# A change to a kernel

A Trainium2 kernel in Tile. Each change is traced through the code before it is run; then its result is given, and at the end why.

## The inputs

From the reference program:

~~~python
D_MODEL = 1024
BATCH = 1
SEQ = 1024
DEPTH = 1
ATT_HEADS = 8
ATT_KV_HEADS = 2
ATT_HEAD_DIM = 64
ATT_GROUP = ATT_HEADS // ATT_KV_HEADS
ATT_Q_DIM = ATT_HEADS * ATT_HEAD_DIM
ATT_KV_DIM = ATT_KV_HEADS * ATT_HEAD_DIM
WINDOW = 128
ATT_BLOCK = 128
ROPE_DIM = ATT_HEAD_DIM // 4
ROPE_THETA = 500000.0
GLA_HEADS = 4
GLA_KEY_DIM = D_MODEL // 2
GLA_VAL_DIM = D_MODEL
GLA_DK = GLA_KEY_DIM // GLA_HEADS
GLA_DV = GLA_VAL_DIM // GLA_HEADS
GLA_GATE_RANK = 16
GLA_GATE_NORM = 16.0
GLA_CHUNK = 64
N_EXPERTS = 16
EXPERT_FF = D_MODEL
CAPACITY_FACTOR = 2
PLE_DIM = 256
EPS = 1e-6
IN_SIZES = (ATT_Q_DIM, ATT_KV_DIM, ATT_KV_DIM,
            GLA_KEY_DIM, GLA_KEY_DIM, GLA_VAL_DIM, GLA_VAL_DIM,
            GLA_GATE_RANK, GLA_GATE_RANK, D_MODEL, D_MODEL)
IN_DIM = ATT_Q_DIM + 2 * ATT_KV_DIM + 2 * GLA_KEY_DIM + 2 * GLA_VAL_DIM + 2 * GLA_GATE_RANK + 2 * D_MODEL
kernel_name = "hybrid_swa_gla_ecmoe_block"
_drawn_inputs = setup_inputs
def setup_inputs(seed: int = 0) -> dict:
    key = jax.random.key(seed)
    ks = jax.random.split(key, 32)
    f32 = jnp.float32
    L, D = DEPTH, D_MODEL
    def w(k, shape, fan_in):
        return jax.random.normal(k, shape, f32) * (fan_in ** -0.5)
    def gain(k, shape):
        return 1.0 + 0.1 * jax.random.normal(k, shape, f32)
    x = jax.random.normal(ks[0], (BATCH, SEQ, D), f32)
    p = jax.random.normal(ks[1], (L, BATCH, SEQ, PLE_DIM), f32)
    offsets = jax.random.randint(ks[2], (BATCH, 1), 0, 1024, dtype=jnp.int32)
    positions = jnp.arange(SEQ, dtype=jnp.int32)[None, :] + offsets
    return {
        "x": x,
        "p": p,
        "positions": positions,
        "norm_mix": gain(ks[3], (L, D)),
        "w_in": w(ks[4], (L, D, IN_DIM), D),
        "gla_gate_up_fwd": w(ks[5], (L, GLA_GATE_RANK, GLA_KEY_DIM), GLA_GATE_RANK),
        "gla_gate_bias_fwd": 1.0 + 0.5 * jax.random.normal(ks[6], (L, GLA_KEY_DIM), f32),
        "gla_gate_up_bwd": w(ks[7], (L, GLA_GATE_RANK, GLA_KEY_DIM), GLA_GATE_RANK),
        "gla_gate_bias_bwd": 1.0 + 0.5 * jax.random.normal(ks[8], (L, GLA_KEY_DIM), f32),
        "attn_sink": 0.5 * jax.random.normal(ks[9], (L, ATT_HEADS), f32),
        "gla_norm": gain(ks[10], (L, GLA_VAL_DIM)),
        "w_branch_attn": w(ks[11], (L, ATT_Q_DIM, D), ATT_Q_DIM),
        "w_branch_gla": w(ks[12], (L, GLA_VAL_DIM, D), GLA_VAL_DIM),
        "w_out": w(ks[13], (L, D, D), D),
        "norm_ffn": gain(ks[14], (L, D)),
        "w_router": w(ks[15], (L, D, N_EXPERTS), D),
        "w_exp_gate": w(ks[16], (L, N_EXPERTS, D, EXPERT_FF), D),
        "w_exp_up": w(ks[17], (L, N_EXPERTS, D, EXPERT_FF), D),
        "w_exp_down": w(ks[18], (L, N_EXPERTS, EXPERT_FF, D), EXPERT_FF),
        "norm_ple": gain(ks[19], (L, D)),
        "w_ple_gate": w(ks[20], (L, D, D), D),
        "w_ple": w(ks[21], (L, PLE_DIM, D), PLE_DIM),
        "norm_final": gain(ks[22], (D,)),
    }
def setup_inputs(seed=0):
    import zlib
    import numpy as np
    out = dict(_drawn_inputs(seed))
    spreads = {}
    factors = {'attn_sink': 8.0, 'norm_ple': 3.221}
    for name, (base, spread) in spreads.items():
        noise = np.random.default_rng([zlib.crc32(name.encode()), seed]).standard_normal(out[name].shape)
        drawn = base * np.exp(spread * noise) if base else spread * noise
        out[name] = __import__('jax').numpy.asarray(drawn.astype(out[name].dtype))
    for name, factor in factors.items():
        out[name] = (out[name] * factor).astype(out[name].dtype)
    return out
~~~

## The kernel

This version passes the check below. Parts that the changes do not touch are left out, as marked.

~~~python
import math
from contextlib import ExitStack
import concourse.bass as bass
import concourse.tile as tile
from concourse import mybir
from concourse._compat import with_exitstack
F32 = mybir.dt.float32
F32R = mybir.dt.float32r
BF16 = mybir.dt.bfloat16
I32 = mybir.dt.int32
U8 = mybir.dt.uint8
AF = mybir.ActivationFunctionType
ALU = mybir.AluOpType
PSUM = bass.MemoryType.PSUM
DRAM = bass.MemoryType.DRAM
X = mybir.AxisListType.X
T = 1024
NT = 8
D = 1024
KC = 8
EPS = 1e-6
NE = 16
INV_FREQ = [float(500000.0 ** (-i / 8.0)) for i in range(8)]
C_QA, C_KA, C_QG, C_KG, C_VG, C_RG, C_Z, C_GA, C_GG = 0, 512, 768, 1280, 1792, 2816, 3840, 3872, 4896
# ... lines 25 to 31 left out
):
# ... lines 33 to 37 left out
    norm_ple, w_pg, w_ple = norm_ple[0], w_pg[0], w_ple[0]
    out = out[0]
    def pool(name, bufs=1, side=None, space=None):
        kw = {}
        if side:
            kw["side"] = side
        if space is not None:
            kw["space"] = space
        if space != DRAM:
            kw["reuse_waits"] = "tile"
        return tc.tile_pool(name=name, bufs=bufs, **kw)
    def dump(name, ap):
        if dbg is not None and name in dbg:
            nc.sync.dma_start(dbg[name], ap)
    const = ctx.enter_context(pool("const"))
    small = ctx.enter_context(pool("small", bufs=3))
    dram = ctx.enter_context(pool("dram", space=DRAM))
    ps = ctx.enter_context(pool("ps", bufs=2, space=PSUM))
    wraw = ctx.enter_context(pool("wraw", bufs=2))
    BUFS = {"mm": 2, "tr": 2, "a": 2, "b": 2}
    def bank(tag="mm"):
        return ps.tile([128, 512], F32, tag=tag, name="ps_" + tag, bufs=BUFS[tag])
    def bcast_row(ap1d, n):
        return bass.AP(tensor=ap1d.tensor, offset=ap1d.offset, ap=[[0, 128], [1, n]])
    def split(hi, lo, src, eng=nc.vector):
        return nc.scalar.copy(hi, src), eng.tensor_sub(lo, src, hi)
    def mm3(out_ps, sh, sl, mh, ml, start, stop):
        nc.tensor.matmul(out_ps, sh, mh, start=start, stop=False)
        nc.tensor.matmul(out_ps, sh, ml, start=False, stop=False)
        nc.tensor.matmul(out_ps, sl, mh, start=False, stop=stop)
    def rstd_of(ssum, n, n_col=1, sp=None):
        sp = sp or small
        eng = nc.vector
        shape = [128, n_col]
        v = sp.tile(shape, F32, name=f"rs_v{n_col}")
        eng.tensor_scalar(v, ssum, 1.0 / n, EPS, op0=ALU.mult, op1=ALU.add)
        y = sp.tile(shape, F32, name=f"rs_y{n_col}")
        t = sp.tile(shape, F32, name=f"rs_t{n_col}")
        eng.tensor_scalar(t.bitcast(I32), v.bitcast(I32), 1, None, op0=ALU.logical_shift_right)
# ... lines 77 to 89 left out
    ident = const.tile([128, 128], F32, name="ident")
# ... lines 91 to 93 left out
    warm = const.tile([128, 1], F32, name="warm")
    nc.vector.memset(warm, 0.0)
    nc.scalar.activation(warm, warm, AF.Sin)
    zero = const.tile([128, 512], BF16, name="zero")
    nc.vector.memset(zero, 0.0)
    def keep_warm(n, cols):
        for _ in range(n):
            nc.tensor.matmul(bank("b")[:, 0:cols], zero[:, 0:128], zero[:, 0:cols], start=True, stop=True)
# ... lines 102 to 104 left out
    aT_h = aT_pool.tile([128, KC, T], F32R, name="aT_h")
    aT_l = aT_pool.tile([128, KC, T], F32R, name="aT_l")
    sT = ExitStack()
    tmpc = sT.enter_context(pool("tmpc"))
    gst = tmpc.tile([32, 128], F32, name="gst")
# ... lines 110 to 114 left out
    posi = tmpc.tile([8, 128], I32, name="posi")
    nc.scalar.dma_start(posi, positions.rearrange("(c p) -> c p", p=128))
    sinkb = const.tile([128, 8], F32, name="sinkb")
    nc.scalar.dma_start(sinkb, bcast_row(sink, 8))
    posf = tmpc.tile([8, 128], F32, name="posf")
# ... lines 120 to 123 left out
    cols = const.tile([128, 40], F32, name="cols")
    nc.vector.tensor_copy(cols, pt[:, 0:40])
    gnorm, nfcol, plcol, posc = cols[:, 0:8], cols[:, 16:24], cols[:, 24:32], cols[:, 32:40]
    cosT = const.tile([128, 8, 8], F32, name="cosT")
    sinT = const.tile([128, 8, 8], F32, name="sinT")
    jp = tmpc.tile([128, 128], I32, name="jp")
    nc.gpsimd.iota(jp, pattern=[[1, 128]], base=0, channel_multiplier=-1)
    bmask = const.tile([128, 128], U8, name="bmask")
    nc.vector.tensor_scalar(bmask, jp, 0.0, None, op0=ALU.is_lt)
    tri = const.tile([128, 128], BF16, name="tri")
    nc.vector.tensor_scalar(tri, jp, 0.0, None, op0=ALU.is_ge)
    ones = const.tile([128, 128], BF16, name="ones")
    nc.gpsimd.memset(ones, 1.0)
    iot = const.tile([128, 128], BF16, name="iot")
    nc.gpsimd.iota(iot, pattern=[[1, 128]], base=1, channel_multiplier=0, allow_small_or_imprecise_dtypes=True)
    tok = const.tile([128, NT, 2], BF16, name="tok")
    nc.gpsimd.iota(tok[:, :, 0], pattern=[[128, NT]], base=0, channel_multiplier=0, allow_small_or_imprecise_dtypes=True)
    nc.gpsimd.iota(tok[:, :, 1], pattern=[[0, NT]], base=0, channel_multiplier=1, allow_small_or_imprecise_dtypes=True)
    posT = const.tile([128, NT, NE], BF16, name="posT")
    sT.close()
    whl = ctx.enter_context(pool("whl", bufs=4))
    def piece(loads, kc=KC, n=256, hl=None, cuts=1, eng=nc.vector):
        raw = wraw.tile([128, kc, n], F32, tag="raw", name="raw")
        h, l = [(hl or whl).tile([128, kc, n], F32R, tag=x if hl else "hi", name=x) for x in ("wh", "wl")]
        for i in range(cuts):
            ks = slice(i * kc // cuts, (i + 1) * kc // cuts)
            for c0, ap in loads:
                nc.sync.dma_start(raw[:, ks, c0:c0 + ap.shape[1]], ap.rearrange("(c p) n -> p c n", p=128)[:, ks])
        for i in range(cuts):
            ks = slice(i * kc // cuts, (i + 1) * kc // cuts)
            split(h[:, ks], l[:, ks], raw[:, ks], eng)
        return h, l
    def proj_tok(ps_ap, w, t, c0, n):
        tt = slice(t * 128, (t + 1) * 128)
        for k in range(KC):
            mm3(ps_ap, aT_h[:, k, tt], aT_l[:, k, tt], w[0][:, k, c0:c0 + n], w[1][:, k, c0:c0 + n],
                k == 0, k == KC - 1)
    def proj_T(ps_ap, w, half, c0, src=None, nk=KC):
        sh, sl = src or (aT_h, aT_l)
        tt = slice(half * 512, half * 512 + 512)
        for k in range(nk):
            mm3(ps_ap, w[0][:, k, c0:c0 + 128], w[1][:, k, c0:c0 + 128], sh[:, k, tt], sl[:, k, tt],
                k == 0, k == nk - 1)
    sZ = ExitStack()
    zp = sZ.enter_context(pool("zp"))
    em = zp.tile([128, 4, 2, 8], F32, name="em")
    sg_d = dram.tile([2, D, T], F32, name="sg_d")
    m1_d = dram.tile([D, T], F32, name="m1_d")
    oT_d = dram.tile([D, T], F32, name="oT_d")
    b_d = dram.tile([4, 4, 128, 512], F32, name="b_d")
    def gate_piece(g, q):
        base = (C_GA, C_GG)[g]
        return piece([(0, w_in[:, base + q * 256: base + (q + 1) * 256])])
# ... lines 177 to 194 left out
    new_sg = lambda: gp.tile([128, 2, 512], F32, tag="sgr", name="sgr", bufs=2)
    kT_h = atA.tile([128, 2, T], F32R, name="kT_h", bufs=1)
    kT_l = atA.tile([128, T], F32R, name="kT_l", bufs=1)
    va = atA.tile([128, NT, 128], F32, name="va", bufs=1)
    identb = atA.tile([128, 128], BF16, name="identb", bufs=1)
    nc.vector.tensor_copy(identb, ident)
    amask = atA.tile([128, 2, 128], BF16, name="amask", bufs=1)
# ... lines 202 to 206 left out
    nsink = atA.tile([128, 8], F32, name="nsink", bufs=1)
    nc.vector.tensor_scalar(nsink, sinkb, -1.0, None, op0=ALU.mult)
    def rope(dst, t, nh, pre):
        v = dst.rearrange("p (h d) -> p h d", d=64)
        t1, t2 = v[:, :, 0:8], v[:, :, 8:16]
        cs = cosT[:, t].unsqueeze(1).to_broadcast([128, nh, 8])
        sn = sinT[:, t].unsqueeze(1).to_broadcast([128, nh, 8])
        tm = [atA.tile([128, nh, 8], F32, name=f"{pre}{i}", bufs=1) for i in range(4)]
        nc.vector.tensor_tensor(tm[0], t1, cs, op=ALU.mult)
        nc.vector.tensor_tensor(tm[1], t2, sn, op=ALU.mult)
        nc.vector.tensor_tensor(tm[2], t2, cs, op=ALU.mult)
        nc.vector.tensor_tensor(tm[3], t1, sn, op=ALU.mult)
        nc.vector.tensor_sub(t1, tm[0], tm[1])
        nc.vector.tensor_add(t2, tm[2], tm[3])
    def kv_tile(t):
        pq = bank("mm")
        proj_tok(pq[:, 0:256], w_kv, t, 0, 256)
        nc.vector.tensor_copy(va[:, t], pq[:, 128:256])
        kt = atA.tile([128, 128], F32, name="kt", bufs=1)
        nc.scalar.copy(kt, pq[:, 0:128])
        rope(kt, t, 2, "rk")
        return kt
    def k_turned(t, kt):
        pt = bank("a")
        tt = slice(t * 128, (t + 1) * 128)
        nc.tensor.transpose(pt[:, 0:128], kt, ident)
        for g in range(2):
            r, o = [slice(i * 64, i * 64 + 64) for i in (g, 1 - g)]
            nc.scalar.copy(kT_h[r, g, tt], pt[r, 0:128])
            nc.gpsimd.tensor_copy(kT_h[o, g, tt], kT_h[r, g, tt])
            nc.vector.tensor_sub(kT_l[r, tt], pt[r, 0:128], kT_h[r, g, tt])
    qts, qT, w_q = [], {}, []
    def q_proj(t):
        qt = qtp.tile([128, 512], F32, name="qt")
        pq = bank("b")
        for g in range(2):
            proj_tok(pq[:, g * 256:(g + 1) * 256], w_q[g], t, 0, 256)
        nc.scalar.copy(qt.rearrange("p (c g d) -> p g c d", g=2, d=64),
                       pq.rearrange("p (g c d) -> p g c d", g=2, d=64))
        rope(qt, t, 8, "rq")
        qts.append(qt)
    with pool("wqp") as wqp, pool("pro", bufs=2) as pro, pool("pro1") as pro1:
        nmix = gp.tile([128, D], F32, tag="sgr", name="nmix", bufs=2)
        ss = pro1.tile([128, NT], F32, name="ssx")
        xts = []
        def load_x(t):
            xt = pro.tile([128, D], F32, name="xt", bufs=4)
            nc.sync.dma_start(xt, x[t * 128:(t + 1) * 128])
            xts.append(xt)
# ... lines 256 to 264 left out
        def norm_tile(t):
            if t + 4 < NT:
                load_x(t + 4)
            if t in (0, 1, 2, 4, 6):
                grp = range(t, t + (2 if t > 1 else 1))
                for u in grp:
                    junk = pro.tile([128, D], F32, name="a")
# ... lines 272 to 275 left out
            a = pro.tile([128, D], F32, name="a")
# ... lines 277 to 284 left out
        def rotary():
            invf = pro1.tile([128, 8], F32, name="invf")
            for i in range(8):
                nc.vector.memset(invf[:, i:i + 1], INV_FREQ[i])
            ang = pro1.tile([128, 8, 8], F32, name="ang")
            nrd = pro1.tile([128, 8, 8], F32, name="nrd")
            nc.vector.tensor_tensor(ang, posc.unsqueeze(2).to_broadcast([128, 8, 8]),
                                    invf.unsqueeze(1).to_broadcast([128, 8, 8]), op=ALU.mult)
            MAGIC = 12582912.0
# ... lines 294 to 316 left out
    zT = zu.tile([128, T], F32R, name="zT")
    U = zu.tile([128, 2, 512], F32R, name="U")
    def z_proj():
        with pool("zw") as zw:
            wz = zw.tile([128, KC, 128], F32, name="wz")
# ... lines 322 to 325 left out
            wz_h = zw.tile([128, KC, 128], F32R, name="wz_h")
            wz_l = zw.tile([128, KC, 128], F32R, name="wz_l")
# ... lines 328 to 335 left out
            U0 = zw.tile([128, 2, 512], F32, name="U0")
# ... lines 337 to 343 left out
            ul = zw.tile([128, 2, 512], F32, name="ul")
            nc.vector.tensor_sub(ul, U0, U)
            pidx = zw.tile([128, 1], I32, name="pidx")
            nc.gpsimd.iota(pidx, pattern=[[0, 1]], base=0, channel_multiplier=1)
            lowm = zw.tile([128, 1], F32, name="lowm")
            nc.vector.tensor_scalar(lowm, pidx, 97.0, None, op0=ALU.is_equal)
            him = zw.tile([128, 1], F32, name="him")
# ... lines 351 to 357 left out
    with pool("lp") as lp:
        one = lp.tile([128, 128], F32, name="one")
        nc.gpsimd.memset(one, 1.0)
        for h in range(4):
            if h in (1, 3):
                gate_proj(0, h // 2 + 1, new_sg)
            lt = lp.tile([128, 4, 512], F32, name="lt", bufs=2)
            lm = lp.tile([128, 4, 512], F32, name="lm", bufs=2)
# ... lines 366 to 374 left out
            mid = small.tile([128, 4, 2, 2], F32, name="mid")
# ... lines 376 to 392 left out
    def q_tile(t):
        pt = bank("tr")
        for c in range(4):
            nc.tensor.transpose(pt[:, c * 128:(c + 1) * 128], qts[t][:, c * 128:(c + 1) * 128], ident)
        qhl = ap2.tile([128, 2, 4, 128], F32R, name="qT")
        pt = pt.rearrange("p (c t) -> p c t", c=4)
        for g in range(2):
            r, o = [slice(i * 64, i * 64 + 64) for i in (g, 1 - g)]
            nc.scalar.copy(qhl[r, g], pt[r])
            nc.vector.tensor_sub(qhl[o, g], pt[r], qhl[r, g])
        qT[t] = qhl
    atT = {}
    def attn_block(b):
        lo_b, hi_b = max(0, b - 1), min(NT - 1, b + 1)
        nk = hi_b - lo_b + 1
        if b % 4 == 0:
            atT[b // 4] = (ap2.tile([128, 4, 512], F32R, name="atT_h", bufs=1),
                           ap2.tile([128, 4, 512], F32R, name="atT_l", bufs=1))
# ... lines 411 to 415 left out
        for cp in range(2):
            cs = slice(2 * cp, 2 * cp + 2)
            sm = [[ap2.tile([128, 384], F32, name="sm", bufs=6) for _ in range(2)] for _ in range(2)]
            nmx = small.tile([128, 2, 2], F32, name="nmx")
            den = small.tile([128, 2, 2], F32, name="den")
# ... lines 421 to 439 left out
            es = small.tile([128, 2, 2], F32, name="es")
            nc.vector.tensor_add(es, sinks[0][:, :, cs], nmx)
            nc.scalar.activation(es, es, AF.Exp)
            rd = small.tile([128, 2, 2], F32, name="rd")
# ... lines 444 to 450 left out
            for j in range(nk):
# ... lines 452 to 456 left out
                pT = ap2.tile([128, 512], F32, name="PT", bufs=3)
# ... lines 458 to 464 left out
    def m1_half(half, q):
        wba_v = w_ba.rearrange("(g c d) n -> g d c n", g=2, d=64)
        hs = slice(half * 512, half * 512 + 512)
        raw = wraw.tile([128, 4, 512], F32, tag="raw", name="raw")
        for g in range(2):
            nc.sync.dma_start(raw[g * 64:(g + 1) * 64], wba_v[g][:, :, q * 512:(q + 1) * 512])
        wh, wl = [whl.tile([128, 4, 512], F32R, tag="hi", name=x) for x in ("wh", "wl")]
        split(wh, wl, raw)
        for c2 in range(2):
            sg = gp.tile([128, 2, 512], F32, tag="sgr", name="sgr", bufs=2)
            rows = slice(q * 512 + c2 * 256, q * 512 + c2 * 256 + 256)
            nc.sync.dma_start(sg, sg_d[0, rows, hs].rearrange("(c p) t -> p c t", p=128))
            for c in range(2):
                pm = bank("mm")
                proj_T(pm, (wh, wl), 0, (c2 * 2 + c) * 128, src=atT[half], nk=4)
                nc.vector.scalar_tensor_tensor(sg[:, c], sg[:, c], 1.0, pm, op0=ALU.add, op1=ALU.mult)
            nc.gpsimd.dma_start(m1_d[rows, hs].rearrange("(c p) t -> p c t", p=128), sg)
    fill = {2: [lambda: gate_proj(0, 3, new_sg)], 3: [lambda: gate_proj(1, 0, new_sg)], 4: [lambda: gate_proj(1, 1, new_sg)], 5: [lambda: m1_half(0, 0)], 6: [lambda: m1_half(0, 1)]}
    q_tile(0)
# ... lines 484 to 493 left out
    sB.close()
    sC = ExitStack()
    g1 = sC.enter_context(pool("g1"))
    g2 = sC.enter_context(pool("g2"))
    gnh = g2.tile([128, 8], F32, name="gnh")
    nc.vector.tensor_scalar(gnh, gnorm, 0.5, None, op0=ALU.mult)
    def gla_head(h):
        hc = slice(h * 128, (h + 1) * 128)
        w_v = piece([(0, w_in[:, C_VG + h * 256:C_VG + (h + 1) * 256])])
        v_h = g2.tile([128, NT, 256], F32R, name="v_h")
        v_l = g1.tile([128, NT, 256], F32R, name="v_l")
        for u in range(4):
# ... lines 506 to 508 left out
            tt = slice(2 * (3 - u), 2 * (3 - u) + 2)
            split(v_h[:, tt], v_l[:, tt], pv)
        w_qk = piece([(0, w_in[:, C_QG + h * 128:C_QG + (h + 1) * 128]),
                      (128, w_in[:, C_KG + h * 128:C_KG + (h + 1) * 128])])
        egm = g2.tile([128, 2, 8], F32, name="egm", bufs=2)
        Q = {}
        def half_qk(half):
            qr = g1.tile([128, 512], F32, name="qr")
            kr = g1.tile([128, 512], F32, name="kr")
            pq = bank()
            proj_T(pq, w_qk, half, 0)
            nc.scalar.mul(qr, pq, 128.0 ** -0.5)
            pk = bank()
            proj_T(pk, w_qk, half, 128)
            nc.scalar.copy(kr, pk)
            return qr, kr
        def quarter(u, qr, kr):
            ls = slice((u % 2) * 256, (u % 2) * 256 + 256)
            b = g1.tile([128, 512], F32, name="b", bufs=2)
            nc.sync.dma_start(b, b_d[h, u])
            ep = g1.tile([128, 2, 256], F32, name="ep", bufs=2)
            en = g1.tile([128, 2, 256], F32, name="en", bufs=2)
# ... lines 531 to 539 left out
            qf = (g2.tile([128, 256], F32R, name="qf_h", bufs=4), g2.tile([128, 256], F32R, name="qf_l", bufs=4))
            qb = (g1.tile([128, 256], F32R, name="qb_h", bufs=2), g1.tile([128, 256], F32R, name="qb_l", bufs=2))
            split(qf[0], qf[1], ep[:, 0])
            split(qb[0], qb[1], ep[:, 1])
            pt = bank("tr")
            for i in range(4):
                nc.tensor.transpose(pt[:, i * 128:(i + 1) * 128],
                                    en.rearrange("p d l -> p (d l)")[:, i * 128:(i + 1) * 128], ident)
            ktk = (g1.tile([128, 2, 2, 128], F32R, name="ktk_h", bufs=2),
                   g1.tile([128, 2, 2, 128], F32R, name="ktk_l", bufs=2))
            pt4 = pt.rearrange("p (d c l) -> p d c l", d=2, c=2)
            split(ktk[0], ktk[1], pt4)
            Q[u] = (qf, qb, ep, en, ktk)
        kvf = g2.tile([128, 7, 256], F32, name="kvf")
        oa = g2.tile([128, NT, 256], F32, name="oa")
        def state(prev, f, kv):
            w = g2.tile([128, 256], F32, name="st", bufs=2)
            if prev is None:
                nc.vector.tensor_copy(w, kv)
            else:
                nc.vector.scalar_tensor_tensor(w, prev[0], prev[1], kv, op0=ALU.mult, op1=ALU.add)
            sh = g2.tile([128, 256], F32R, name="sh", bufs=2)
            sl = g2.tile([128, 256], F32R, name="sl", bufs=2)
            nc.scalar.mul(sh, w, f)
            nc.vector.scalar_tensor_tensor(sl, w, f, sh.bitcast(F32), op0=ALU.mult, op1=ALU.subtract)
            return (w, f), (sh, sl)
        st, sp = None, None
        hq = {}
        def ensure(u):
            if u in Q:
                return
            if u // 2 not in hq:
                hq[u // 2] = half_qk(u // 2)
            quarter(u, *hq[u // 2])
        AM = {}
        def intra(u):
# ... lines 576 to 582 left out
            am = g2.tile([128, 2, 128], F32, name="am")
# ... lines 584 to 586 left out
            amh = g1.tile([128, 2, 128], F32R, name="amh")
            aml = g1.tile([128, 2, 128], F32R, name="aml")
            split(amh, aml, am)
            AM[u] = amh, aml
        intra(3)
        for u in (3, 2, 1, 0):
            qf, qb, _, _, ktk = Q[u]
            amh, aml = AM[u]
            po = bank("b").rearrange("p (a n) -> p a n", a=2)
            for j in (1, 0):
                n = 2 * u + j
# ... lines 598 to 600 left out
                if n > 0:
                    mm3(pk[:, 1], ktk[0][:, 1, j], ktk[1][:, 1, j], v_h[:, n], v_l[:, n], True, True)
                    ensure((n - 1) // 2)
                    f = small.tile([128, 1], F32, name="fb")
                    nc.vector.tensor_mul(f, egm[:, 1, n:n + 1], em[:, h, 1, n - 1:n])
                    st, sp = state(st, f, pk[:, 1])
                if n < 7:
                    mm3(pk[:, 0], ktk[0][:, 0, j], ktk[1][:, 0, j], v_h[:, n], v_l[:, n], True, True)
                    nc.scalar.copy(kvf[:, n], pk[:, 0])
                if j == 0 and u:
                    intra(u - 1)
                mm3(po[:, j], amh[:, j], aml[:, j], v_h[:, n], v_l[:, n], True, old is None)
                if old is not None:
                    mm3(po[:, j], qb[0][:, ls], qb[1][:, ls], old[0], old[1], False, True)
            nc.scalar.copy(oa[:, 2 * u:2 * u + 2], po)
        w_r = piece([(0, w_in[:, C_RG + h * 256:C_RG + (h + 1) * 256])])
        w_g = gate_piece(1, 3) if h == 3 else None
        st, sp = None, None
        for n in range(1, 8):
            f = small.tile([128, 1], F32, name="ff")
            nc.vector.tensor_mul(f, egm[:, 0, n - 1:n], em[:, h, 0, n:n + 1])
            st, sp = state(st, f, kvf[:, n - 1])
            po = bank("b")
            qf = Q[n // 2][0]
            ls = slice((n % 2) * 128, (n % 2) * 128 + 128)
            mm3(po[:, 0:256], qf[0][:, ls], qf[1][:, ls], sp[0], sp[1], True, True)
            nc.vector.tensor_add(oa[:, n], po[:, 0:256], oa[:, n])
        rT = g2.tile([128, 2, T], F32, name="rT")
        for c in range(2):
            for half in range(2):
                pr = bank()
                proj_T(pr, w_r, half, c * 128)
                th = g2.tile([128, 512], F32, name="th")
# ... lines 634 to 636 left out
        dst = rT if h < 3 else wraw.tile([128, 2, T], F32, tag="raw", name="raw")
        ss = small.tile([128, NT], F32, name="ss8")
        for n in range(NT):
            jk = g2.tile([128, 256], F32, tag="am", name="jk")
# ... lines 641 to 653 left out
        if h < 3:
            nc.gpsimd.dma_start(oT_d[h * 256:(h + 1) * 256].rearrange("(c p) t -> p c t", p=128), rT)
        return dst, w_g
    for h in range(4):
        oT_last, w_g = gla_head(h)
    sC.close()
    sZ.close()
    rawX = ctx.enter_context(pool("rawX", bufs=2))
    rawA = ctx.enter_context(pool("rawA", bufs=4))
    rawB = ctx.enter_context(pool("rawB", bufs=2))
    rawE = ctx.enter_context(pool("rawE", bufs=2))
    def slot(p, shape, dt=F32):
        return p.tile([128, *shape], dt, tag="hi" if p is whl else "raw", name="slot")
    def parts(raw, shape, pools, eng=nc.vector):
        hi, lo = [slot(p, shape, F32R) for p in pools]
        nc.scalar.copy(hi, raw)
        if eng is None:
            nc.vector.tensor_sub(lo[:, 0:2], raw[:, 0:2], hi[:, 0:2])
            nc.gpsimd.tensor_sub(lo[:, 2:4], raw[:, 2:4], hi[:, 2:4])
        else:
            eng.tensor_sub(lo, raw, hi)
        return hi, lo
    last_load = [None]
    def loaded(p, shape, ap, queue=nc.sync):
        raw = slot(p, shape)
        last_load[0] = queue.dma_start(raw, ap.rearrange("(c p) n -> p c n", p=128)).ins
        return raw
    def mpiece(w, k0, c0, rawp, pools, eng=nc.vector, gain=None, queue=nc.sync):
        raw = loaded(rawp, (4, 512), w[k0 * 128:(k0 + 4) * 128, c0:c0 + 512], queue)
        if gain is None:
            return parts(raw, (4, 512), pools, eng)
        hi, lo = [slot(p, (4, 512), F32R) for p in pools]
        for k in range(4):
            g = gain[:, k0 + k:k0 + k + 1]
            nc.scalar.mul(hi[:, k], raw[:, k], g)
            nc.vector.scalar_tensor_tensor(lo[:, k], raw[:, k], g, hi[:, k].bitcast(F32), op0=ALU.mult, op1=ALU.subtract)
        return hi, lo
    LL, AA = (whl, whl), (rawA, rawA)
    def bg_load(q, p):
        return loaded(p, (KC, 256), w_bg[:, q * 256:(q + 1) * 256])
    bg = [parts(bg_load(0, rawX), (KC, 256), LL)]
    oT = []
    for h, rp in enumerate((rawX, wraw, rawX)):
        oT.append(parts(loaded(rp, (2, T), oT_d[h * 256:(h + 1) * 256]), (2, T), AA if h < 2 else (rawB, rawB)))
    after_oT = last_load[0]
    oT.append(parts(oT_last, (2, T), (rawE, rawE)))
    with pool("sgp", bufs=2, side="right") as sgp:
        gate_proj(1, 3, lambda: [sgp.tile([128, 512], F32, name="sgh") for _ in range(2)], w_g)
    sA.close()
    rawC = ctx.enter_context(pool("rawC", bufs=4, side="right"))
    sM = ExitStack()
    mg = sM.enter_context(pool("mg", bufs=2, side="right"))
    mT = [slot(rawC, (KC, 256)) for _ in range(4)]
    for q in range(4):
        if q + 1 < 4:
            bg.append(parts(bg_load(q + 1, wraw if q == 0 else rawX), (KC, 256), LL))
        wh, wl = bg[q]
        rows = slice(q * 256, q * 256 + 256)
        sg2, m12, pms = [], [], {}
        for half in range(2):
            hs = slice(half * 512, half * 512 + 512)
            sg = mg.tile([128, 2, 512], F32, name="sg2")
            m1 = mg.tile([128, 2, 512], F32, name="m1r")
            with tc.issue_after(after_oT):
                nc.sync.dma_start(sg, sg_d[1, rows, hs].rearrange("(c p) t -> p c t", p=128))
                nc.sync.dma_start(m1, m1_d[rows, hs].rearrange("(c p) t -> p c t", p=128))
            sg2.append(sg)
            m12.append(m1)
        groups = [(half, c) for half in range(2) for c in range(2)]
        if q == 0:
            order = [(k, g) for k in range(KC) for g in groups]
        else:
            order = [(k, (half, c)) for half in range(2) for k in range(KC) for c in range(2)]
        for k, (half, c) in order:
            if k == 0:
                pms[half, c] = bank("b" if half else "mm")
            hs = slice(half * 512, half * 512 + 512)
            cs = slice(c * 128, c * 128 + 128)
            mm3(pms[half, c], wh[:, k, cs], wl[:, k, cs], oT[k // 2][0][:, k % 2, hs], oT[k // 2][1][:, k % 2, hs],
                k == 0, k == KC - 1)
            if k == KC - 1:
                sg = sg2[half][:, c]
                nc.vector.scalar_tensor_tensor(sg, sg, 1.0, pms[half, c], op0=ALU.add, op1=ALU.mult)
                for i in range(2):
                    ts = slice(i * 256, i * 256 + 256)
                    nc.vector.tensor_add(mT[2 * half + i][:, 2 * q + c], sg[:, ts], m12[half][:, c, ts])
    wo = {(0, 0): mpiece(w_out, 0, 0, wraw, LL)}
    for k, c, pl in ((1, 0, AA), (0, 1, AA), (1, 1, LL)):
        wo[k, c] = mpiece(w_out, 4 * k, 512 * c, wraw if c else rawX, pl)
    sM.close()
    TW = D + NE + 1
    h_d = dram.tile([T, D], F32, name="h_d")
    xn_d = dram.tile([T, TW], F32, name="xn_d")
    pw_d = dram.tile([512, D], F32, name="pw_d")
    so1 = ExitStack()
    o1 = so1.enter_context(pool("o1", side="right"))
    sO = ExitStack()
    o2 = sO.enter_context(pool("o2", bufs=2, side="right"))
    nffn = o2.tile([128, D], F32, name="nffn", bufs=1)
    nc.sync.dma_start(nffn, bcast_row(norm_ffn, D))
    wr = o1.tile([128, KC, 32], F32, name="wr")
    nc.vector.memset(wr, 0.0)
    nc.sync.dma_start(wr[:, :, 0:NE], w_router.rearrange("(c p) e -> p c e", p=128))
    affA = o1.tile([128, NT, NE], F32, name="affA")
    for k in range(KC):
        nc.vector.tensor_scalar(wr[:, k], wr[:, k], nfcol[:, k:k + 1], None, op0=ALU.mult)
    grp = {0: (0, 2), 2: (2, 4), 4: (4, 6), 6: (6, 7), 7: (7, 8)}
    cand = {g: o1.tile([NE, (b - a) * 128], F32, name=f"cand{g}") for g, (a, b) in grp.items()}
    place = {t: cand[g][:, (t - a) * 128:(t - a + 1) * 128] for g, (a, b) in grp.items() for t in range(a, b)}
    top = [o1.tile([NE, 128], F32, name=f"top{i}") for i in range(2)]
    srt = o1.tile([NE, 128], F32, name="srt")
    hs2 = o1.tile([NE, 128], F32, name="hs2")
    def top128(src, dst, n):
        for r in range(min(n, 128) // 8):
            m8 = dst[:, 8 * r:8 * r + 8]
            nc.vector.max(m8, src[:, 0:n])
            if r < min(n, 128) // 8 - 1:
                nc.vector.match_replace(out=src[:, 0:n], in_to_replace=m8, in_values=src[:, 0:n], imm_value=-1.0)
    def larger(dst, a, b):
        nc.vector.tensor_tensor(dst, a, b[:, ::-1], op=ALU.max)
    def merge(b):
        larger(top[1], top[0], b)
        assert ordered([top[1], top[0]], 64) == 1
    def ordered(b, s):
        cur = 0
        while s:
            v = b[cur].rearrange("p (g a s) -> p g a s", a=2, s=s)
            w = b[1 - cur].rearrange("p (g a s) -> p g a s", a=2, s=s)
            nc.vector.tensor_tensor(w[:, :, 0], v[:, :, 0], v[:, :, 1], op=ALU.max)
            nc.vector.tensor_tensor(w[:, :, 1], v[:, :, 0], v[:, :, 1], op=ALU.min)
            cur = 1 - cur
            s //= 2
        return cur
    def sorted2(dst, src):
        a, b = src[:, 0:64], src[:, 64:128][:, ::-1]
        nc.vector.tensor_tensor(dst[:, 0:64], a, b, op=ALU.max)
        nc.vector.tensor_tensor(dst[:, 64:128], a, b, op=ALU.min)
        assert ordered([dst, src], 32) == 0
    def msplit(t):
        hl = slot(rawB, (2, KC, 128), F32R)
        split(hl[:, 0], hl[:, 1], mT[t // 2][:, :, t % 2 * 128:t % 2 * 128 + 128], nc.gpsimd if t else nc.vector)
        return hl
    def p_load(pool_, t0):
        raw = slot(pool_, (2, 4, 256))[:, 0]
        nc.sync.dma_start(raw, p[t0 * 128:(t0 + 4) * 128].rearrange("(c p) n -> p c n", p=128))
        return raw
    def p_turned(raw, pT):
        for g in range(2):
            pt = bank("tr")
            for c in range(4):
                nc.tensor.transpose(pt[:, c * 128:(c + 1) * 128],
                                    raw[:, 2 * g + c // 2, c % 2 * 128:c % 2 * 128 + 128], ident)
            sl = slice(2 * g, 2 * g + 2)
            split(pT[:, 0, sl], pT[:, 1, sl], pt.rearrange("p (t c k) -> p t c k", t=2, c=2))
    def p_product(pw, pT, wp, i):
        for c in range(2):
            cc = slice(c * 512, c * 512 + 512)
            po = bank("b")
            for k in range(2):
                mm3(po, pT[:, 0, i, k], pT[:, 1, i, k], wp[0][:, k, cc], wp[1][:, k, cc], k == 0, k == 1)
            nc.scalar.mul(pw[:, i % 2, cc], po, 0.5)
    for t in range(NT):
        tt = slice(t * 128, (t + 1) * 128)
        ht = o2.tile([128, D], F32, name="ht")
        nc.sync.dma_start(ht, x[tt])
        if t == 0:
            hl = {0: msplit(0)}
        if t + 1 < NT:
            hl[t + 1] = msplit(t + 1)
        mh, ml = hl[t][:, 0], hl[t][:, 1]
        for c in range(2):
            po = bank("mm")
            for k in range(KC):
                w = wo[k // 4, c]
                mm3(po, mh[:, k], ml[:, k], w[0][:, k % 4], w[1][:, k % 4], k == 0, k == KC - 1)
            cc = slice(c * 512, c * 512 + 512)
            nc.vector.scalar_tensor_tensor(ht[:, cc], po, 0.5, ht[:, cc], op0=ALU.mult, op1=ALU.add)
        nc.gpsimd.dma_start(h_d[tt], ht)
        xa = o2.tile([128, TW], F32, name="xa", bufs=1)
        ss = small.tile([128, 1], F32, name="ss")
        junk = o2.tile([128, D], BF16, name="junk", bufs=1)
        sq = nc.scalar.activation(junk, ht, AF.Square, accum_out=ss).ins
        rs = rstd_of(ss, D)
        hT = o2.tile([128, KC, 128], F32, name="hT", bufs=1)
# ... lines 838 to 843 left out
        pl = bank("a")
        for k in range(KC):
            g = slice(k % 4 * 32, k % 4 * 32 + 32)
            nc.tensor.matmul(pl[g, 0:128], wr[:, k], hT[:, k], start=k < 4, stop=k >= 4)
        lg4 = o2.tile([128, 128], F32, name="lg4", bufs=1)
# ... lines 849 to 851 left out
        lg = small.tile([128, NE], F32, name="lg")
        nc.vector.tensor_reduce(lg, pa[:, 0:128].rearrange("p (g e) -> p e g", g=4)[:, 0:NE], axis=X, op=ALU.add)
        nmx = small.tile([128, 1], F32, name="nmx1")
# ... lines 855 to 857 left out
        den = small.tile([128, 1], F32, name="den1")
        nc.scalar.activation(aff, lg, AF.Exp, bias=nmx, scale=rs, accum_out=den)
        rd = small.tile([128, 1], F32, name="rd1")
# ... lines 861 to 863 left out
        nc.tensor.transpose(pa[0:NE, 0:128], aff, ident)
        placed = nc.scalar.copy(place[t], pa[0:NE, 0:128]).ins
        nc.gpsimd.tensor_mul(xa[:, 0:D], ht, nffn)
        nc.gpsimd.tensor_copy(xa[:, D:D + NE], aff)
        nc.gpsimd.tensor_copy(xa[:, D + NE:TW], rs)
        nc.gpsimd.dma_start(xn_d[tt], xa)
        if t == 2:
            p_raw = p_load(rawX, 0)
            with tc.issue_after(sq):
                wp = parts(loaded(rawX, (2, D), w_ple), (2, D), (rawC, rawC), nc.gpsimd)
        if t == 5:
            pT = slot(rawC, (2, 4, 2, 128), F32R)
            with tc.issue_after(sq):
                p_turned(p_raw, pT)
        if t == 2:
# ... lines 879 to 888 left out
    sO.close()
    eg = ctx.enter_context(pool("eg", bufs=2))
    gtl = o1.tile([NE, 2, 128], F32, name="gtl")
    cg = o1.tile([NE, 2], F32, name="cg")
# ... lines 893 to 899 left out
    thr = o1.tile([128, 2, NE], F32, name="thr")
    nc.vector.tensor_copy(thr, pt[:, 0:2 * NE].rearrange("p (i e) -> p i e", i=2))
    msk = o1.tile([128, 2, NT, NE], BF16, name="msk")
# ... lines 903 to 908 left out
    for t in range(NT - 1):
        n = NT - 1 - t
        for a in range(2):
            nc.tensor.matmul(prv[:, a, t + 1:NT], ones, msk[:, a, t:t + 1].to_broadcast([128, n, NE]),
                             start=False, stop=t == NT - 2 and a == 1)
    pr = pr[:, 0:256].rearrange("p (a t e) -> p a t e", a=2, t=NT)
    sl0 = o1.tile([128, NT, NE], F32, name="sl0")
    sl1 = o1.tile([128, NT, NE], F32, name="sl1")
    nc.vector.tensor_tensor(sl0, pr[:, 0], msk[:, 0], op=ALU.mult)
    nc.vector.tensor_tensor(sl1, pr[:, 1], thr[:, 1:2].to_broadcast([128, NT, NE]), op=ALU.add)
    nc.vector.tensor_tensor(sl1, sl1, msk[:, 1], op=ALU.mult)
    placing = nc.vector.tensor_tensor(posT, sl0, sl1, op=ALU.add).ins
    st = {}
    def tokens(e):
        oh = eg.tile([128, NT, 128], BF16, name="oh", bufs=1)
        nc.vector.tensor_tensor(oh, posT[:, :, e:e + 1].to_broadcast([128, NT, 128]),
                                iot.unsqueeze(1).to_broadcast([128, NT, 128]), op=ALU.is_equal)
        pi = bank("a")
        for t in range(NT):
            nc.tensor.matmul(pi[:, 0:2], oh[:, t], tok[:, t], start=t == 0, stop=t == NT - 1)
        idx = eg.tile([128, 1], I32, name="idx", bufs=NE)
        ins = nc.vector.tensor_scalar(idx, pi[:, 0:1], pi[:, 1:2], None, op0=ALU.add).ins
        st[e] = dict(idx=idx)
        return ins
    def gather(e):
        xg = st[e]["xg"] = eg.tile([128, TW], F32, name="xg", bufs=1)
        return nc.gpsimd.indirect_dma_start(
            out=xg, out_offset=None, in_=xn_d[:, :],
            in_offset=bass.IndirectOffsetOnAxis(ap=st[e]["idx"][:, 0:1], axis=0)).ins
    for e in range(2):
        found = tokens(e)
        gathered = gather(e)
    tokens(2)
    for i in range(4):
        if i % 2 == 0:
            pw = slot(rawX, (2, D))
        p_product(pw, pT, wp, i)
        if i % 2:
            nc.scalar.dma_start(pw_d[(i - 1) * 128:(i + 1) * 128].rearrange("(c p) n -> p c n", p=128), pw)
    so1.close()
    sE = ExitStack()
    e2 = sE.enter_context(pool("e2", side="right"))
    rawD = ctx.enter_context(pool("rawD"))
    cycle = [wraw] * 2 + [rawE] * 2 + [rawB] * 2 + [rawC] * 4 + [rawD]
    pairs = [LL, LL, AA, AA, (rawX, rawX)]
    first_pairs = pairs[:4] * 2
    n_pieces = [0]
    def next_pool():
        n_pieces[0] += 1
        return cycle[(n_pieces[0] - 1) % len(cycle)]
    def next_parts():
        n = n_pieces[0] - 1
        return first_pairs[n] if n < len(first_pairs) else pairs[(n + 1) % len(pairs)]
    def transposed(src, th, tl, g):
        pt = bank("tr")
        for c in range(4):
            nc.tensor.transpose(pt[:, c * 128:(c + 1) * 128],
                                src[:, (g * 4 + c) * 128:(g * 4 + c + 1) * 128], ident)
        split(th[:, g * 4:g * 4 + 4], tl[:, g * 4:g * 4 + 4], pt.rearrange("p (c t) -> p c t", c=4))
    def part(po, src, w, k2, c):
        n = n_pieces[0]
        eng = nc.gpsimd if n < 3 else None if n % 6 == 3 else nc.vector
        with ExitStack() as es:
            if n < 5:
                for ins in (found, placed):
                    es.enter_context(tc.issue_after(ins))
            if 6 <= n < 10:
                es.enter_context(tc.issue_after(gathered))
            wh, wl = mpiece(w, 4 * k2, 512 * c, next_pool(), next_parts(), eng, queue=nc.gpsimd if 6 <= n < 10 else nc.sync)
        for k in range(4):
            kk = 4 * k2 + k
            mm3(po, src[0][:, kk], src[1][:, kk], wh[:, k], wl[:, k], kk == 0, kk == KC - 1)
    def hl_pair(po, name, **kw):
        return [po.tile([128, KC, 128], F32R, name=name + x, **kw) for x in ("_h", "_l")]
    def begin(e, after=None):
        st[e]["xt"] = hl_pair(e2, "xt")
        col = st[e]["col"] = eg.tile([128, NE + 1], F32, name="col", bufs=NE)
        with tc.issue_after(after) if after else ExitStack():
            nc.scalar.copy(col, st[e]["xg"][:, D:TW])
        for g in range(2):
            transposed(st[e]["xg"], *st[e]["xt"], g)
    with tc.issue_after(placing):
        keep_warm(60, 256)
    begin(0)
    for e in range(NE):
        s = st[e]
        hid = e2.tile([128, D], F32, tag="hid", name="hid", bufs=2)
        hT = hl_pair(e2, "hT")
        for c in range(2):
            cc = slice(c * 512, c * 512 + 512)
            pg = bank("mm")
            for k2 in range(2):
                part(pg, s["xt"], w_eg[e], k2, c)
            silu = nc.scalar.activation(hid[:, cc], pg, AF.Silu, scale=s["col"][:, NE:NE + 1])
            pu = bank("mm")
            for k2 in range(2):
                part(pu, s["xt"], w_eu[e], k2, c)
            nc.vector.scalar_tensor_tensor(hid[:, cc], pu, s["col"][:, NE:NE + 1], hid[:, cc], op0=ALU.mult, op1=ALU.mult)
            transposed(hid, *hT, c)
        pd = [bank("b"), bank("b")]
        for c in range(2):
            part(pd[c], hT, w_ed[e], 0, c)
            if c == 0 and e + 1 < NE:
                begin(e + 1, silu.ins)
        if e + 2 < NE:
            gather(e + 2)
        if e + 3 < NE:
            tokens(e + 3)
        y = e2.tile([128, D], F32, tag="hid", name="y", bufs=2)
        for c in range(2):
            part(pd[c], hT, w_ed[e], 1, c)
            nc.scalar.mul(y[:, c * 512:c * 512 + 512], pd[c], s["col"][:, e:e + 1])
        nc.gpsimd.indirect_dma_start(out=h_d[:, :], in_=y, in_offset=None, compute_op=ALU.add,
                                     out_offset=bass.IndirectOffsetOnAxis(ap=s["idx"][:, 0:1], axis=0))
    def next_slot(shape, dt=F32):
        return slot(next_pool(), shape, dt)
    p_raw = p_load(next_pool(), 4)
    wp = parts(loaded(next_pool(), (2, D), w_ple), (2, D), next_parts())
    pT = next_slot((2, 4, 2, 128), F32R)
    p_turned(p_raw, pT)
    wg = {(k, 0): mpiece(w_pg, 4 * k, 0, next_pool(), next_parts(), gain=plcol) for k in range(2)}
    pws = {}
    for i in range(4):
        if i % 2 == 0:
            pw = next_slot((2, D))
        p_product(pw, pT, wp, i)
        pws[4 + i] = pw[:, i % 2]
    sE.close()
    f2 = ctx.enter_context(pool("f2", bufs=2, side="right"))
    hs_ = {}
    def rows(src, t, n=2):
        r = next_pool().tile([128, 2, D], F32, tag="raw", name="raw")
        return r, nc.sync.dma_start(r[:, 0:n], src[t * 128:(t + n) * 128].rearrange("(c p) n -> p c n", p=128)).ins
    def keep(d, t, n, r):
        d.update({t + i: r[:, i] for i in range(n)})
    r, first = rows(h_d, 0, 1)
    keep(hs_, 0, 1, r)
    with tc.issue_after(first):
        wg.update({(k, 1): mpiece(w_pg, 4 * k, 512, next_pool(), next_parts(), gain=plcol) for k in range(2)})
        keep(hs_, 1, 2, rows(h_d, 1)[0])
        keep(pws, 0, 2, rows(pw_d, 0)[0])
        nfin = next_pool().tile([128, 2, D], F32, tag="raw", name="raw")[:, 0]
        nc.sync.dma_start(nfin, bcast_row(norm_final, D))
        for t in (2, 4, 6):
            keep(hs_, t + 1, 2 if t < 6 else 1, rows(h_d, t + 1, 2 if t < 6 else 1)[0])
            if t == 2:
                keep(pws, t, 2, rows(pw_d, t)[0])
    F = {}
    def front(t):
        ht = hs_[t]
        nT = hl_pair(f2, "nT")
        for g in range(2):
            transposed(ht, *nT, g)
        junk = f2.tile([128, D], BF16, name="junk", bufs=1)
        ss = small.tile([128, 1], F32, name="ssf")
        nc.scalar.activation(junk, ht, AF.Square, accum_out=ss)
        rs = rstd_of(ss, D)
        rh = small.tile([128, 1], F32, name="rsh", bufs=4)
        nc.vector.tensor_scalar(rh, rs, 0.5, None, op0=ALU.mult)
        F[t] = ht, nT, rh
    def ple(t):
        tt = slice(t * 128, (t + 1) * 128)
        ht, nT, rh = F[t]
        pw = pws[t]
        last = t == NT - 1
        groups = [(0, 512), (512, 256), (768, 256)] if last else [(0, 512), (512, 512)]
        ss = small.tile([128, 3], F32, name="ss3")
        for i, (c0, n) in enumerate(groups):
            po = bank("mm")
            for k in range(KC):
                w = wg[k // 4, c0 // 512]
                ws = slice(c0 % 512, c0 % 512 + n)
                mm3(po[:, 0:n], nT[0][:, k], nT[1][:, k], w[0][:, k % 4, ws], w[1][:, k % 4, ws], k == 0, k == KC - 1)
            cc = slice(c0, c0 + n)
            sg = f2.tile([128, 512], F32, name="sg3")[:, 0:n]
            nc.scalar.activation(sg, po[:, 0:n], AF.Tanh, scale=rh)
            nc.vector.scalar_tensor_tensor(sg, sg, 1.0, pw[:, cc], op0=ALU.add, op1=ALU.mult)
            nc.vector.tensor_add(ht[:, cc], ht[:, cc], sg)
            nc.scalar.activation(sg, ht[:, cc], AF.Square, accum_out=ss[:, i:i + 1])
        sm = small.tile([128, 1], F32, name="ssm")
        nc.vector.tensor_reduce(sm, ss[:, 0:len(groups)], axis=X, op=ALU.add)
        rs = rstd_of(sm, D)
        for c in range(2):
            cc = slice(c * 512, c * 512 + 512)
            nc.vector.scalar_tensor_tensor(ht[:, cc], ht[:, cc], rs, nfin[:, cc], op0=ALU.mult, op1=ALU.mult)
            (nc.sync if last else nc.gpsimd).dma_start(out[tt, cc], ht[:, cc])
    front(0)
    front(1)
# ... lines 1097 to 1100 left out
_INS = ['x', 'p', 'positions', 'norm_mix', 'w_in', 'gla_gate_up_fwd', 'gla_gate_bias_fwd',
        'gla_gate_up_bwd', 'gla_gate_bias_bwd', 'attn_sink', 'gla_norm', 'w_branch_attn',
        'w_branch_gla', 'w_out', 'norm_ffn', 'w_router', 'w_exp_gate', 'w_exp_up', 'w_exp_down',
        'norm_ple', 'w_ple_gate', 'w_ple', 'norm_final']
_OUTS = [((1, 1024, 1024), 'float32')]
def kernel(**inputs):
    import numpy as _np
    import concourse.bacc as _bacc
    import concourse.tile as _tile
    from concourse import mybir as _mybir
    from concourse.bass_utils import run_bass_kernel_spmd as _run
    nc = _bacc.Bacc("TRN2", target_bir_lowering=False, num_devices=1)
    arrays, args = {}, []
    for name in _INS:
        a = _np.ascontiguousarray(inputs[name])
        arrays[f"in_{name}_dram"] = a
        args.append(nc.dram_tensor(f"in_{name}_dram", a.shape, _mybir.dt.from_np(a.dtype), kind="ExternalInput").ap())
    for i, (shape, dtype) in enumerate(_OUTS):
        dt = _mybir.dt.from_np(_np.dtype(dtype))
        args.append(nc.dram_tensor(f"out_{i}_dram", shape, dt, kind="ExternalOutput").ap())
    with _tile.TileContext(nc) as tc:
        tile_hybrid_block(tc, *args)
    r = _run(nc, [arrays], core_ids=[0])
    got = tuple(r.results[0][f"out_{i}_dram"] for i in range(len(_OUTS)))
    return got[0]
~~~

## The check

Each version is built for the chip and then run in the instruction-level simulator with its race detector on. The run must end, and the outputs must be finite and agree with the reference within bounds. A version can fail by a data race, a semaphore race, a deadlock, NaN or inf, wrong values, a read of memory that it has not written, or a refusal by the build. The simulator fills memory that was never written with NaN and refuses most reads of bytes that still belong to an earlier tile. Tile gives a tile its slot at its first write; tiles of one tag take their slots in the order in which the code first writes them, while other ready work may be reordered; a deadlock over slots is found when the kernel is built. The race detector takes semaphore waits and drains, with what follows from them, as order. Queue order serves between TensorE's matmuls and transposes, except in the row-tile case below; on another engine it does not order a compute instruction's write after an earlier compute instruction's read, whatever the distance. It also counts as data races, when nothing orders them, two engines on one PSUM bank and 32-partition quadrant, reads included; two matmuls from different row tiles of one tiling mode into one bank and quadrant; and two Pool instructions in which different Q7 cores both read or both write the same 16 partitions, the cores being counted from each operand's start partition. A wait on an engine's compute instruction covers its earlier compute instructions. Most reads of SBUF or PSUM bytes last written under another tensor's name are refused, padding included.

## Change 1, to the kernel above

~~~diff
--- before.py
+++ after.py
@@ -744,7 +744,6 @@
     TW = D + NE + 1
     h_d = dram.tile([T, D], F32, name="h_d")
     xn_d = dram.tile([T, TW], F32, name="xn_d")
-    pw_d = dram.tile([512, D], F32, name="pw_d")
     so1 = ExitStack()
     o1 = so1.enter_context(pool("o1", side="right"))
     sO = ExitStack()
@@ -939,26 +938,21 @@
         found = tokens(e)
         gathered = gather(e)
     tokens(2)
+    pws = {}
     for i in range(4):
         if i % 2 == 0:
             pw = slot(rawX, (2, D))
         p_product(pw, pT, wp, i)
-        if i % 2:
-            nc.scalar.dma_start(pw_d[(i - 1) * 128:(i + 1) * 128].rearrange("(c p) n -> p c n", p=128), pw)
+        pws[i] = pw[:, i % 2]
     so1.close()
     sE = ExitStack()
     e2 = sE.enter_context(pool("e2", side="right"))
     rawD = ctx.enter_context(pool("rawD"))
-    cycle = [wraw] * 2 + [rawE] * 2 + [rawB] * 2 + [rawC] * 4 + [rawD]
-    pairs = [LL, LL, AA, AA, (rawX, rawX)]
-    first_pairs = pairs[:4] * 2
+    cycle = [wraw] * 2 + [rawE] * 2 + [rawB] * 2 + [rawA] * 4 + [rawD] + [rawC] * 4
     n_pieces = [0]
     def next_pool():
         n_pieces[0] += 1
         return cycle[(n_pieces[0] - 1) % len(cycle)]
-    def next_parts():
-        n = n_pieces[0] - 1
-        return first_pairs[n] if n < len(first_pairs) else pairs[(n + 1) % len(pairs)]
     def transposed(src, th, tl, g):
         pt = bank("tr")
         for c in range(4):
@@ -967,17 +961,19 @@
         split(th[:, g * 4:g * 4 + 4], tl[:, g * 4:g * 4 + 4], pt.rearrange("p (c t) -> p c t", c=4))
     def part(po, src, w, k2, c):
         n = n_pieces[0]
-        eng = nc.gpsimd if n < 3 else None if n % 6 == 3 else nc.vector
-        with ExitStack() as es:
-            if n < 5:
-                for ins in (found, placed):
-                    es.enter_context(tc.issue_after(ins))
-            if 6 <= n < 10:
-                es.enter_context(tc.issue_after(gathered))
-            wh, wl = mpiece(w, 4 * k2, 512 * c, next_pool(), next_parts(), eng, queue=nc.gpsimd if 6 <= n < 10 else nc.sync)
-        for k in range(4):
-            kk = 4 * k2 + k
-            mm3(po, src[0][:, kk], src[1][:, kk], wh[:, k], wl[:, k], kk == 0, kk == KC - 1)
+        rows = slice(k2 * 512, k2 * 512 + 512)
+        with tc.issue_after(gathered) if 11 <= n < 17 else ExitStack():
+            raw = loaded(next_pool(), (4, 512), w[rows, c * 512:c * 512 + 512], nc.gpsimd if 11 <= n < 17 else nc.sync)
+        for j in range(2):
+            hl = slot(whl, (2, 2, 512), F32R)
+            with ExitStack() as es:
+                if n < 3:
+                    for ins in (found, placed):
+                        es.enter_context(tc.issue_after(ins))
+                split(hl[:, 0], hl[:, 1], raw[:, 2 * j:2 * j + 2], nc.gpsimd if n < 2 or n % 6 == 3 and j else nc.vector)
+            for k in range(2):
+                kk = 4 * k2 + 2 * j + k
+                mm3(po, src[0][:, kk], src[1][:, kk], hl[:, 0, k], hl[:, 1, k], kk == 0, kk == KC - 1)
     def hl_pair(po, name, **kw):
         return [po.tile([128, KC, 128], F32R, name=name + x, **kw) for x in ("_h", "_l")]
     def begin(e, after=None):
@@ -1022,12 +1018,12 @@
                                      out_offset=bass.IndirectOffsetOnAxis(ap=s["idx"][:, 0:1], axis=0))
     def next_slot(shape, dt=F32):
         return slot(next_pool(), shape, dt)
+    cycle, n_pieces = [rawC] * 4 + [wraw] * 2 + [rawE] * 2 + [rawB] * 2 + [rawD], [0]
     p_raw = p_load(next_pool(), 4)
-    wp = parts(loaded(next_pool(), (2, D), w_ple), (2, D), next_parts())
+    wp = parts(loaded(next_pool(), (2, D), w_ple), (2, D), (next_pool(), next_pool()))
     pT = next_slot((2, 4, 2, 128), F32R)
     p_turned(p_raw, pT)
-    wg = {(k, 0): mpiece(w_pg, 4 * k, 0, next_pool(), next_parts(), gain=plcol) for k in range(2)}
-    pws = {}
+    wg = {(k, 0): mpiece(w_pg, 4 * k, 0, next_pool(), LL, gain=plcol) for k in range(2)}
     for i in range(4):
         if i % 2 == 0:
             pw = next_slot((2, D))
@@ -1044,15 +1040,12 @@
     r, first = rows(h_d, 0, 1)
     keep(hs_, 0, 1, r)
     with tc.issue_after(first):
-        wg.update({(k, 1): mpiece(w_pg, 4 * k, 512, next_pool(), next_parts(), gain=plcol) for k in range(2)})
+        wg.update({(k, 1): mpiece(w_pg, 4 * k, 512, next_pool(), AA, gain=plcol) for k in range(2)})
         keep(hs_, 1, 2, rows(h_d, 1)[0])
-        keep(pws, 0, 2, rows(pw_d, 0)[0])
         nfin = next_pool().tile([128, 2, D], F32, tag="raw", name="raw")[:, 0]
         nc.sync.dma_start(nfin, bcast_row(norm_final, D))
         for t in (2, 4, 6):
             keep(hs_, t + 1, 2 if t < 6 else 1, rows(h_d, t + 1, 2 if t < 6 else 1)[0])
-            if t == 2:
-                keep(pws, t, 2, rows(pw_d, t)[0])
     F = {}
     def front(t):
         ht = hs_[t]
~~~

### Trace

1. Hunks in order.
   - (a) `pw_d` is no longer allocated in DRAM.
   - (b) The store of `pw` to `pw_d` goes, and `pws[i] = pw[:, i % 2]` keeps views of two rawX tiles. `cycle` becomes 15 entries using rawA and drops rawX. `pairs`, `first_pairs` and `next_parts` go.
   - (c) `part` loads one `raw` [128,4,512] and splits it as two whl tiles of shape (2,2,512). The gpsimd queue serves 11 <= n < 17, and the `found`/`placed` edges apply for n < 3.
   - (d) In the tail, `cycle, n_pieces` are rebound to 11 entries, `wp` takes two `next_pool()` slots, and wg uses LL.
   - (e) The second wg pair uses AA, and both reloads of `pws` from `pw_d` go.

2. Names. Is any removed name still read? `pws = {}` now stands before the first p_product loop, and `pws[4 + i]` adds to the same dict. Printed uses of `next_parts`, `pairs` and `pw_d` are all removed. `rows = slice(...)` inside `part` is local to it. `cycle, n_pieces = ...` is bound in the function that defines `next_pool`, so the closure sees the new list and the new counter. After one call the counter is 1 and `cycle[0]` is rawC.

3. rawX lifetime. rawX has bufs=2. i=0 takes one slot and i=2 the other; both stay until `ple(3)`.
   - Earlier tenants are `p_raw`, last read by `p_turned(p_raw, pT)` at t == 5, and the raw of w_ple, last read by `parts`. Both readers precede the first p_product in the code, and `p_turned` waits on nothing from `pw`.
   - Later tenants: the new `cycle` lists have no rawX, and `(rawX, rawX)` went with `pairs`. No later first write is left to wait for these two slots.
   - Contents: `nc.scalar.mul(pw[:, i % 2, cc], po, 0.5)` with c = 0, 1 writes all 1024 columns of each view, and `ple` reads `pw[:, cc]` from the same tile under the same name. The removed DRAM round trip carried the same values for t = 0..3.

4. Shapes in `part`. `rows` is k2*512 to k2*512+512, equal to the former `w[k0 * 128:(k0 + 4) * 128]` with k0 = 4*k2. After `loaded`, raw[p, c, n] is row c*128+p of that block.
   - For j = 0, `raw[:, 0:2]` fills hl; for j = 1, `raw[:, 2:4]`. `hl[:, 0]` and `hl[:, 1]` are [128,2,512], matching the slice.
   - kk runs 4*k2 + 2*j + k: 0,1 / 2,3 / 4,5 / 6,7. Start falls on kk = 0 only and stop on kk = 7 only, so each bank's group stays a single group.
   - The moving operand `hl[:, 0, k]` is 128 x 512 F32R, one bank wide, as before. Column slices agree with `c * 512`.

5. Engines of the split. `n < 2 or n % 6 == 3 and j` picks gpsimd for n = 0, 1 in both halves and for n = 3, 9, 15 in half 1 only. All operands (`raw`, `hl`) lie in SBUF; the Trainium skill's PSUM page bars GpSimd only from PSUM. The subtraction starts at partition 0 on all 128 partitions, so each Q7 core reads and writes only its own 16. It reads `hl[:, 0]`, written by ScalarE, across engines; both touch one Tile tile, so a semaphore is generated. No bank is touched by the split.

6. Space. hl is 2*2*512*4 = 8192 bytes, the size of the (4,512) pieces whl held. No pool's bufs grows and none is added, so there is no sum to form.

7. Slots of whl. Can four slots deadlock? Before the experts they hold wo[0,0] and wo[1,1] as hi/lo, last read by the t = 7 matmuls.
   - n = 0 takes hl 1, 2 and n = 1 takes 3, 4; n = 2 needs the release of hl 1, which is the release by n = 0's six matmuls on j = 0.
   - Those need xt of `begin(0)`, and `begin(0)` needs `gather(0)`, which needs `tokens(0)`, which needs `posT`. None of these takes a whl slot.
   - Middle trip n = 96: its two hl wait for n = 94's matmuls, earlier in code and in the same order. Last trip n = 191 is alike.

8. Raw slots in the main cycle.
   - n = 0, 1: wraw; its tenants were raw loads for wo[0,1] and wo[1,1], freed by `parts`.
   - n = 2, 3: rawE, freed when oT[3] is consumed.
   - n = 4, 5: rawB, freed after `msplit(7)`'s tile is consumed.
   - n = 6..9: rawA, holding wo[1,0] and wo[0,1] until the t = 7 matmuls, all earlier.
   - n = 10: rawD. n = 11..14: rawC, whose `wp` and `pT` end with p_product(i = 3), also earlier.
   - n = 15, 16 return to wraw, freed by the splits of n = 0, 1.

9. Queue edges. Could `issue_after(gathered)` close a cycle? `gathered` is gather(1). xg has bufs=1, so it waits for `begin(0)`'s reads of xg 0. `begin(0)` needs neither loads 11..16 nor any hl. Load n = 11 is traced after gather(2), while the edge asks only for gather(1). For n < 3 the edges bind ScalarE copies behind `placed` and VectorE subtractions behind `found`. Both targets come earlier in the code and depend on no expert piece. Pieces n = 3, 4 lose their edges, which gave order only; data waits remain.

10. Tail by index.
    - 0 p_raw rawC; 1 w_ple raw rawC; 2, 3 wp rawC; 4 pT wraw; 5 wg(0,0) raw wraw; 6 wg(1,0) raw rawE; 7 pw rawE; 8 pw rawB; 9 h row tile 0 rawB; 10 wg(0,1) raw rawD.
    - 11 wg(1,1) raw rawC; 12 h 1-2 rawC; 13 nfin rawC; 14 h 3-4 rawC; 15 h 5-6 wraw; 16 h 7 wraw.
    - Indices 11..14 wait for p_turned, `parts` and the p_products; 15 and 16 wait for pT and for wg(0,0)'s multiplies. None of those waits for h_d or `first`, so no loop closes.
    - Permanent holders: whl 4 of 4 (wg c = 0), rawA 4 of 4 (wg c = 1), rawX 2 of 2, rawE 1, rawB 2, wraw 2, and 3 of rawC beside the transient index 11. None exceeds its bufs. Lines 1097-1100 are left out; no slot above needs a ple to finish.

11. Reads of partial tiles. `p_load` uses only `[:, 0]`, nfin only `[:, 0]`, h tiles 0 and 7 only `r[:, 0:1]`; each reader stays inside what its DMA wrote. Removing the `pw_d` loads leaves `pws` 0..7 complete: 0..3 from rawX, 4..7 from rawE and rawB.

12. Weighing. No fault stands on the printed lines. The riskiest new access is the late read of `pws[0..3]` in rawX across all experts; it is closed by both `cycle` lists containing no rawX. Next is the tail's tight slot count, closed by the index list of step 10. A pass is the likely result, with residual doubt over slot scheduling at build.

Verdict before the run: it passes the check (chance of passing: 87 in 100).

### Result

The version passed the check.

## Why change 1 passed

A near version deadlocked:

~~~text
DeadlockException: Deadlock detected!
Tile slot_14998 (needed by I-15000, InstActivation from kernel.py::688) is waiting for a slot of tag 'raw' of pool 'rawA' (bufs=4); all of that tag's slots are held by raw_14982, slot_14986, slot_14987, slot_14996.
If the tiles on a line above must be live at the same time, raise bufs= for their tag or give some of them another tag.
  line 1113, in kernel: with _tile.TileContext(nc) as tc:
~~~

From that version to this one:

~~~diff
--- before.py
+++ after.py
@@ -1019,4 +1019,5 @@
     def next_slot(shape, dt=F32):
         return slot(next_pool(), shape, dt)
+    cycle, n_pieces = [rawC] * 4 + [wraw] * 2 + [rawE] * 2 + [rawB] * 2 + [rawD], [0]
     p_raw = p_load(next_pool(), 4)
     wp = parts(loaded(next_pool(), (2, D), w_ple), (2, D), (next_pool(), next_pool()))
~~~

The tightest place is slot supply in the tail, where `wg` fixes both parts of its second pair in rawA (`AA`), and rawA has four slots. The code keeps that right with `cycle, n_pieces = [rawC] * 4 + [wraw] * 2 + [rawE] * 2 + [rawB] * 2 + [rawD], [0]`: the list holds no rawA, and the count restarts at 0.

The near version lacks that line, so the 15-entry cycle with `[rawA] * 4` goes on from 16 * 12 = 192, position 192 % 15 = 12. Tail request 0 then takes position 12, and requests 9, 10 and 11 take positions 6, 7 and 8, all rawA: the first h_d row tile, then the two raw loads of the second wg pair. The row tile and four wg parts must live together: five tiles for four slots.

The message states the tag, pool and bufs. Likely raw_14982 is the row tile, slot_14986 and slot_14987 the parts of wg(0,1), slot_14996 the raw load of wg(1,1), and slot_14998 the hi part that `nc.scalar.mul(hi[:, k], raw[:, k], g)` writes. The row tile is released only after a `ple` that needs this very wg piece. With the rebind it sits in rawB and the raws in rawD and rawC.

On a chip. No chip run of this version is shown, and a pass in the simulator leaves that open.

The trace in hindsight. The forecast was right. Step 10 decided it: its index list recounts correctly, with four wg parts alone in rawA, and step 2 had checked that the closure sees the new list and counter. Step 3 is false in "both stay until `ple(3)`": the tile of i=0 holds `pws` 0 and 1, read last by `ple(0)` and `ple(1)`; only the i=2 tile serves `ple(2)` and `ple(3)`. Step 9 is false in "For n < 3 the edges bind ... VectorE subtractions behind `found`": at n=0 and 1 the subtractions go to gpsimd, so only n=2 has VectorE ones. Step 1 is false in "drops rawX": the old `cycle` held no rawX, which stood only in `pairs`. Step 5 stops its list at n = 3, 9, 15, but `n % 6 == 3` holds for every sixth piece up to 189. None of these alters the outcome. Step 12 ranked rawX first, though the near run broke in rawA. The pass settles the doubt over slot scheduling.

To carry over. When a rotating pool list and its counter are shared across phases, recount from the running index which pool each later request lands in, and add the long-lived tiles given to fixed pools against each pool's bufs.
